# A change to a kernel

A Trainium2 kernel in raw Bass. Each change is traced through the code before it is run; then its result is given, and at the end why.

## The inputs

From the reference program:

~~~python
D_MODEL = 1024
BATCH = 1
SEQ = 256
DEPTH = 2
CONV_DIM = 512
CONV_WIDTH = 31
SB_HEADS = 8
SB_HEAD_DIM = 64
SB_DIM = SB_HEADS * SB_HEAD_DIM
SB_BLOCK = 128
GLA_HEADS = 4
GLA_DK = 128
GLA_DV = 128
GLA_KDIM = GLA_HEADS * GLA_DK
GLA_VDIM = GLA_HEADS * GLA_DV
GLA_GATE_RANK = 16
GLA_GATE_TAU = 16.0
GLA_CHUNK = 64
N_BRANCH = 3
IN_SIZES = (2 * CONV_DIM, 3 * SB_DIM, GLA_KDIM, GLA_KDIM, GLA_VDIM, GLA_VDIM, GLA_GATE_RANK, N_BRANCH * D_MODEL)
IN_COLS = 2 * CONV_DIM + 3 * SB_DIM + 2 * GLA_KDIM + 2 * GLA_VDIM + GLA_GATE_RANK + N_BRANCH * D_MODEL
D_FF = 2816
N_EXPERTS = 8
TOP_K = 2
D_FF_EXPERT = 3584
N_ADA = 6
EPS = 1e-6
kernel_name = 'hybrid_gated_conv_stickbreak_gla_moe'
_drawn_inputs = setup_inputs
def setup_inputs(seed: int = 0) -> dict:
    key = jax.random.key(seed)
    ks = iter(jax.random.split(key, 40))
    def nrm(shape, scale):
        return jax.random.normal(next(ks), shape, jnp.float32) * scale
    def gain(shape):
        return 1.0 + nrm(shape, 0.02)
    L = DEPTH
    ND = (DEPTH + 1) // 2
    NM = DEPTH // 2
    return {
        'x': nrm((BATCH, SEQ, D_MODEL), 1.0),
        'c': nrm((BATCH, D_MODEL), 1.0),
        'ada_w': nrm((L, D_MODEL, N_ADA * D_MODEL), 0.5 * D_MODEL ** -0.5),
        'ada_b': nrm((L, N_ADA * D_MODEL), 0.02),
        'mix_pre_g': gain((L, D_MODEL)),
        'mix_post_g': gain((L, D_MODEL)),
        'ffn_pre_g': gain((L, D_MODEL)),
        'ffn_post_g': gain((L, D_MODEL)),
        'w_in': nrm((L, D_MODEL, IN_COLS), D_MODEL ** -0.5),
        'gla_a2': nrm((L, GLA_GATE_RANK, GLA_KDIM), GLA_GATE_RANK ** -0.5),
        'gla_a_b': nrm((L, GLA_KDIM), 0.02),
        'conv_dw': nrm((L, CONV_WIDTH, CONV_DIM), CONV_WIDTH ** -0.5),
        'conv_dw_b': nrm((L, CONV_DIM), 0.02),
        'conv_ln_g': gain((L, CONV_DIM)),
        'conv_ln_b': nrm((L, CONV_DIM), 0.02),
        'gla_norm_g': gain((L, GLA_VDIM)),
        'w_conv_out': nrm((L, CONV_DIM, D_MODEL), CONV_DIM ** -0.5),
        'w_sb_out': nrm((L, SB_DIM, D_MODEL), SB_DIM ** -0.5),
        'w_gla_out': nrm((L, GLA_VDIM, D_MODEL), GLA_VDIM ** -0.5),
        'w_o': nrm((L, D_MODEL, D_MODEL), D_MODEL ** -0.5),
        'ffn_w_gate': nrm((ND, D_MODEL, D_FF), D_MODEL ** -0.5),
        'ffn_w_up': nrm((ND, D_MODEL, D_FF), D_MODEL ** -0.5),
        'ffn_w_down': nrm((ND, D_FF, D_MODEL), D_FF ** -0.5),
        'router_w': nrm((NM, D_MODEL, N_EXPERTS), D_MODEL ** -0.5),
        'moe_w_gate': nrm((NM, N_EXPERTS, D_MODEL, D_FF_EXPERT), D_MODEL ** -0.5),
        'moe_w_up': nrm((NM, N_EXPERTS, D_MODEL, D_FF_EXPERT), D_MODEL ** -0.5),
        'moe_w_down': nrm((NM, N_EXPERTS, D_FF_EXPERT, D_MODEL), D_FF_EXPERT ** -0.5),
    }
def setup_inputs(seed=0):
    import zlib
    import numpy as np
    out = dict(_drawn_inputs(seed))
    spreads = {}
    factors = {'mix_post_g': 2.83,
     'ffn_post_g': 4.062,
     'gla_a_b': 8.0,
     'conv_dw_b': 4.358,
     'conv_ln_g': 3.386,
     'gla_norm_g': 8.0}
    for name, (base, spread) in spreads.items():
        noise = np.random.default_rng([zlib.crc32(name.encode()), seed]).standard_normal(out[name].shape)
        drawn = base * np.exp(spread * noise) if base else spread * noise
        out[name] = __import__('jax').numpy.asarray(drawn.astype(out[name].dtype))
    for name, factor in factors.items():
        out[name] = (out[name] * factor).astype(out[name].dtype)
    return out
~~~

## The kernel

This version passes the check below. Parts that the changes do not touch are left out, as marked.

~~~python
from contextlib import ExitStack
import concourse.bass as bass
import numpy as np
from concourse import mybir
F32 = mybir.dt.float32
F32R = mybir.dt.float32r
I32 = mybir.dt.int32
U32 = mybir.dt.uint32
ALU = mybir.AluOpType
ACT = mybir.ActivationFunctionType
P = 128
D = 1024
T = 256
DEPTH = 2
KC = D // P
CONV = 512
TAPS = 31
SB_HEADS, SB_DH = 8, 64
GLA_HEADS, GLA_D = 4, 128
CH = 64
# ... lines 21 to 36 left out
O_GLA = O_SB + 3 * 512
O_LR = O_GLA + 4 * 512
O_GATES = O_LR + RANK
def z_columns():
    cols = [(CONV, False), (0, False), (CONV + 256, False), (256, False)]
    for part in range(3):
        cols += [(O_SB + 512 * part + 256 * h, part == 2) for h in range(2)]
    for part in range(4):
        cols += [(O_GLA + 512 * part + 256 * h, part == 2) for h in range(2)]
    cols += [(O_GATES + 256 * u, False) for u in range(G_UNITS)]
    return cols
def plan():
    units = [("ada", 0, 0, k) for k in range(KC)]
    for layer in range(DEPTH):
# ... lines 51 to 57 stand in the diff
        if layer == 0:
            later = [("ada", 1, g, k) for g in range(3) for k in range(KC)]
            for t in range(PAIRS + 1):
                if t < PAIRS:
                    units += [("gate", 0, t, 0)] + later[:1] + [("up", 0, t, 0)] + later[1:2]
                    later = later[2:]
                if t:
                    units += [("down", 0, t - 1, 0)] + later[:1]
                    later = later[1:]
    return units
PLAN = plan()
N_UNITS = len(PLAN)
W_UNITS = [u for u in PLAN if u[0] != "ada"]
# ... lines 71 to 76 stand in the diff
        if u[0] == "z" and u[2] < 28:
            own = (0, 1, 2)
            if u[2] == 0:
                last[2] = w - 1
        elif u[0] in ("z", "out"):
            own = (0, 1)
        else:
            own = (0, 1, 3)
            if u[:1] + u[2:3] == ("wo", 0):
                last[3] = w - 1
        slot[u] = min(own, key=lambda i: last[i])
        freed[u] = last[slot[u]] + 1
        last[slot[u]] = w
    return slot, freed
# ... lines 91 to 95 left out
for _name, _n in (("mix_pre_g", 8), ("mix_post_g", 8), ("ffn_pre_g", 8), ("ffn_post_g", 8),
                  ("ada_b", 48), ("gla_a_b", 4), ("conv_dw_b", 4), ("conv_ln_g", 4),
                  ("conv_ln_b", 4), ("gla_norm_g", 4), ("conv_dw", 4 * TAPS)):
# ... lines 99 to 103 left out
A_H = A_X + 2048
A_GATES = A_H + 2048
A_Y = A_GATES + 6144
YW = TAPS - 1 + T
# ... lines 108 to 125 left out
def program(nc, x_t, vecs, glr_w, a2, router, stream, experts, out_t):
    with ExitStack() as ctx:
        def sb(name, shape, dt=F32):
            return ctx.enter_context(nc.sbuf_tensor(name, shape, dt))
        def sem(name):
            return ctx.enter_context(nc.semaphore(name))
# ... lines 132 to 139 left out
        bank = [ctx.enter_context(nc.psum_tensor(f"bank{i}", [P, 512], F32)) for i in range(8)]
        WB = bank[0:3]
        Z = bank[3:5]
        O = bank[5:7]
        M = bank[7]
# ... lines 145 to 170 left out
        ypad = area(A_Y, 4, YW)
        sq, sk, sv = area(A_SQ, 4, T), area(A_SK, 4, T), area(A_SV, 2, 512)
        gq, gk, gv, gg = area(A_GQ, 4, T), area(A_GK, 4, T), area(A_GV, 2, 512), area(A_GG, 4, T)
        conv_acc, conv_tmp = area(A_H, 4, T), area(A_H + 1024, 4, T)
# ... lines 175 to 190 left out
        SH_M, SC_M, G_M, SH_F, SC_F, G_F, A_M, P_M, A_F, P_F = range(10)
        def vec(layer, name):
            at, n = VECS[name]
            at += C_VEC + V_LAYER * layer
            return ar[:, at:at + n]
# ... lines 196 to 242 left out
        ada_summed, ada_reduced, mods_ready = sem("ada_summed"), sem("ada_reduced"), sem("mods_ready")
# ... lines 244 to 252 left out
        la_ready, la_read, soft_ready = sem("log_a_ready"), sem("log_a_read"), sem("softplus_ready")
        cum_ready, exp_ready, dec_ready = sem("cumulated"), sem("exponentials_ready"), sem("decayed_ready")
        ke_ready, sc_ready, ke_copied, sc_copied = (sem("k_end_turned"), sem("gla_scores_ready"),
                                                    sem("k_end_copied"), sem("gla_scores_copied"))
        sc_masked, ds_ready, st_ready = sem("gla_scores_masked"), sem("d_state_ready"), sem("states_ready")
        go_ready, go_copied, gs_ready = sem("gla_o_ready"), sem("gla_o_copied"), sem("gla_sums_ready")
        gr_ready = sem("gla_roots_ready")
        conv_done, mean_ready, mean_copied, centred = (sem("conv_done"), sem("conv_mean_ready"),
                                                       sem("conv_mean_copied"), sem("conv_centred"))
        cv_squared, var_ready, cv_root, cv_scaled = (sem("conv_squared"), sem("conv_var_ready"),
                                                   sem("conv_root_ready"), sem("conv_scaled"))
        cv_silu, gg_silu, gates_ready = sem("conv_silu_ready"), sem("gg_silu_ready"), sem("gates_ready")
        a_split, c_split, s_split = sem("conv_split"), sem("gla_split"), sem("merged_split")
        merged_pair, merged_hi = sem("merged_pair"), sem("merged_high")
# ... lines 267 to 273 stand in the diff
        moe_consts = sem("moe_constants_written")
        sel_ready, sel_turned = sem("selection_ready"), sem("selection_turned")
        gathered, xe_hi_done, xe_split = sem("gathered"), sem("expert_input_high"), sem("expert_input_split")
        silu_done, act_done, turned = sem("silu_done"), sem("act_done"), sem("act_turned")
        ae_hi_done, ae_split = sem("act_high"), sem("act_split")
        ye_copied, scattered, moe_added = sem("expert_y_copied"), sem("scattered"), sem("moe_added")
        sel_zeroed, sel_w_ready = sem("selection_zeroed"), sem("weighted_selection_ready")
        block = ctx.enter_context(nc.Block())
        def mixer_units(layer):
            return [u for u in W_UNITS if u[1] == layer and u[0] in ("z", "out", "wo")]
        def mixer_place(u):
            return mixer_units(u[1]).index(u)
        BANKS = {}
        used = [0] * 7
# ... lines 288 to 301 left out
        def wait_read(eng, u):
            for b, before in BANKS[u]:
                eng.wait_ge(bank_read[b], before + 1)
# ... lines 305 to 318 left out
        def _(sp):
            def load(n, value, src):
                sp.wait_ge(released, value)
                sp.dma_start(raw[:, n % RAW, :], src).then_inc(loaded[n % RAW], 16)
# ... lines 323 to 337 left out
                        load(N_UNITS + s, step * EU + q * RAW + (N_UNITS + s - RAW + 1),
                             experts[bass.ds(expert * EU + q * RAW + s, 1), :, :].rearrange(
                                 "a p n -> p (a n)"))
            with sp.Fori(0, N_EXP) as g:
                expert_step(g, g)
            over_steps(sp, expert_step)
            sp.wait_ge(x_updated, 2 * DEPTH * KC)
            sp.dma_start(out_t, x).then_inc(stored, 16)
            sp.wait_ge(stored, 16)
        @block.gpsimd
        def _(pool):
            pool.memset(neg, -1.0).then_inc(consts, 1)
            pool.memset(ones, 1.0).then_inc(consts, 1)
            pool.memset(ar[:, C_EPS:C_EPS + 8], EPS).then_inc(consts, 1)
            pool.wait_ge(consts, 3)
            pool.affine_select(l_neg, neg, [[-1, P]], ALU.is_ge, 0.0, 0, 1).then_inc(consts, 1)
            pool.affine_select(ident, ones, [[-1, P]], ALU.is_equal, 0.0, 0, 1).then_inc(consts, 1)
            for layer in range(DEPTH):
                if layer:
                    pool.wait_ge(ada_reduced, 6)
                    pool.wait_ge(ff_split, PAIRS)
# ... lines 359 to 364 stand in the diff
                        pool.wait_ge(sp_ready, layer * SB_HEADS + i + 1)
                        pool.affine_select(s, s, [[0, 2], [1, P]], ALU.is_gt, 0.0, 0, -1).then_inc(sp_masked, 1)
                    if i:
                        e = stick_e[(i - 1) % 2][:, :, 0:P]
                        pool.wait_ge(att_ready, layer * SB_HEADS + i)
                        pool.affine_select(e, e, [[0, 2], [1, P]], ALU.is_gt, 0.0, 0, -1).then_inc(att_masked, 1)
                pool.wait_ge(sc_copied, 2 * (layer + 1))
                both = area(A_GQ, 8, P)
                pool.affine_select(both, both, [[0, 8], [1, P]], ALU.is_ge, 0.0, 0, -1).then_inc(pool_step, 1)
                pool.wait_ge(pool_step, layer + 1)
                pool.memset(both[0:CH, :, CH:P], 0.0).then_inc(sc_masked, 1)
            pool.wait_ge(c_split, DEPTH)
            pool.dma_start(router_sb, router).then_inc(router_loaded, 16)
            pool.iota(iota, [[1, P]], 0, 0, allow_small_or_imprecise_dtypes=True).then_inc(moe_consts, 1)
            pool.iota(iota8, [[1, 8]], 0, 0, allow_small_or_imprecise_dtypes=True).then_inc(moe_consts, 1)
            pool.affine_select(tril, ones, [[1, P]], ALU.is_gt, 0.0, 0, -1).then_inc(moe_consts, 1)
        @block.scalar
        def _(act):
            steps, norms = [0], [0]
            def link(ins):
                steps[0] += 1
                ins.then_inc(act_step, 1)
                act.wait_ge(act_step, steps[0])
            def write_hi(u):
                slot = POS[u] % RAW
                act.wait_ge(loaded[slot], 16 * (POS[u] // RAW + 1))
                if FREED[u]:
                    act.wait_ge(consumed, FREED[u])
                act.activation(w_hi[SLOT[u]], raw[:, slot, :], ACT.Copy).then_inc(hi_written, 1)
# ... lines 394 to 422 left out
            neg_b = area(C_DEC, 16)[:, 0:4]
            def evacuate(layer, i, u):
                if u[0] == "z" and i in (0, 2):
                    if i == 2:
                        wait_read(act, ("z", layer, 1, 0))
                    copy_unit(u, sig, ACT.Sigmoid)
                elif u[0] == "z" and 4 <= i < 10:
                    part, h = divmod(i - 4, 2)
                    to = sv[:, :, 256 * h:256 * h + 256] if part == 2 else (sq, sk)[part][:, 2 * h:2 * h + 2, :]
                    copy_unit(u, to, scale=SB_DH ** -0.5 if part == 0 else 1.0)
                elif u[0] == "z" and 10 <= i < Z_UNITS:
                    part, h = divmod(i - 10, 2)
                    to = gv[:, :, 256 * h:256 * h + 256] if part == 2 else \
                        (gq, gk, None, gg)[part][:, 2 * h:2 * h + 2, :]
# ... lines 437 to 444 stand in the diff
                elif u[0] == "wo":
                    if i == 36:
                        act.wait_ge(s_split, 4 * (layer + 1))
                    q = i - 36
                    act.wait_ge(consumed, WPOS[u] + 1)
                    act.activation(squares[:, 2 * q:2 * q + 2, :], two(bank[BANKS[u][0][0]]),
                                   ACT.Square).then_inc(norm_squares, 1)
                    copy_unit(u, y[:, 2 * q:2 * q + 2, :])
            def stick_ln(layer, hh):
                n = layer * SB_HEADS + hh
                e = flat(stick_e[hh % 2])
                act.wait_ge(z_ready, n + 1)
                if hh >= 2:
# ... lines 458 to 466 left out
            def log_a(layer, half):
# ... lines 468 to 470 left out
                for k in range(2):
                    h = 2 * half + k
                    act.activation(cum[:, h, :], M[:, T * k:T * k + T], ACT.Abs,
                                   bias=vec(layer, "gla_a_b")[:, h:h + 1]).then_inc(la_read, 1)
                    act.activation(gap[:, h, :], M[:, T * k:T * k + T], ACT.Relu,
                                   bias=neg_b[:, h:h + 1], scale=-1.0).then_inc(la_read, 1)
            def hook(layer, i):
                if i == 1:
# ... lines 479 to 488 left out
                    act.activation(neg_b, vec(layer, "gla_a_b"), ACT.Copy, scale=-1.0).then_inc(lr_copied, 1)
# ... lines 490 to 498 left out
                if i == 21:
                    log_a(layer, 1)
                    act.wait_ge(la_read, 8 * (layer + 1))
# ... lines 502 to 528 left out
                if i == 28:
                    act.wait_ge(centred, layer + 1)
                    act.activation(conv_tmp, conv_acc, ACT.Square).then_inc(cv_squared, 1)
# ... lines 532 to 534 left out
                if i == 30:
                    act.wait_ge(cv_scaled, layer + 1)
                    for c in range(4):
                        act.activation(conv_tmp[:, c, :], conv_acc[:, c, :], ACT.Silu,
                                       bias=vec(layer, "conv_ln_b")[:, c:c + 1],
                                       scale=vec(layer, "conv_ln_g")[:, c:c + 1]).then_inc(cv_silu, 1)
# ... lines 541 to 545 left out
                    b = {31: 1, 32: 0, 34: 2}[i]
                    g = gates[:, 8 * b:8 * b + 8, :]
                    act.activation(g, g, ACT.Sigmoid).then_inc(gates_ready, 1)
                if i in (36, 37):
                    merged_high(layer, i - 36)
            def mixer_norms(layer):
                norm()
                norm_x(2 * layer + 1)
                shift(layer, SH_F, 2 * layer + 2, split_too=(layer == 0))
            act.wait_ge(vec_loaded, 16)
            act.activation(cond, ar[:, C_VEC + DEPTH * V_LAYER:C_VEC + N_VEC], ACT.Silu).then_inc(cond_ready, 1)
            act.wait_ge(consts, 5)
            act.wait_ge(x_loaded, 16)
# ... lines 559 to 566 stand in the diff
                if layer == 0:
                    for i, u in enumerate(FFN_UNITS):
                        if i < LAG:
                            evacuate(layer, 38 + i, units[38 + i])
                        write_hi(u)
                        if i >= LAG:
                            b = FFN_UNITS[i - LAG]
                            if b[0] == "gate":
                                if b[2] >= 2:
                                    act.wait_ge(ff_split, b[2] - 1)
                                copy_unit(b, silu_g[b[2] % 2], ACT.Silu)
                        if i == 1:
                            mixer_norms(layer)
                else:
                    for i in (38, 39):
                        evacuate(layer, i, units[i])
# ... lines 583 to 629 left out
        def _(dve):
            steps, norms = [0], [0]
            def link(ins):
                steps[0] += 1
                ins.then_inc(dve_step, 1)
# ... lines 635 to 642 left out
            def add_ada(u):
# ... lines 644 to 646 left out
                acc = ada_acc[layer, g]
                w = raw[:, n % RAW, :]
                if k == 0:
                    if (layer, g) == (0, 1):
                        dve.wait_ge(ada_reduced, 1)
                    ins = dve.tensor_scalar(acc, w, cond[:, 0:1], None, ALU.mult)
                else:
                    ins = dve.scalar_tensor_tensor(acc, w, cond[:, k:k + 1], acc, ALU.mult, ALU.add)
                ins.then_inc(released, 1)
# ... lines 656 to 658 left out
            def finish_mods(layer, g):
                dve.wait_ge(ada_reduced, 3 * layer + g + 1)
                at = C_MOD + 80 * layer + 16 * g
                link(dve.tensor_tensor(ar[:, at:at + 16], M[:, 16 * g:16 * g + 16],
                                       vec(layer, "ada_b")[:, 16 * g:16 * g + 16], ALU.add))
                if g == 0:
                    ins = dve.scalar_tensor_tensor(mod(layer, A_M), mod(layer, SC_M), 1.0,
                                                   vec(layer, "mix_pre_g"), ALU.add, ALU.mult)
                elif g == 1:
                    ins = dve.tensor_tensor(mod(layer, P_M), mod(layer, G_M), vec(layer, "mix_post_g"), ALU.mult)
                else:
                    link(dve.tensor_tensor(mod(layer, P_F), mod(layer, G_F), vec(layer, "ffn_post_g"), ALU.mult))
                    ins = dve.scalar_tensor_tensor(mod(layer, A_F), mod(layer, SC_F), 1.0,
                                                   vec(layer, "ffn_pre_g"), ALU.add, ALU.mult)
                ins.then_inc(mods_ready, 1)
                dve.wait_ge(mods_ready, 3 * layer + g + 1)
            def split(hi, lo, src, done, value):
                link(dve.tensor_copy(hi, src))
                dve.tensor_tensor(lo, src, f32(hi), ALU.subtract).then_inc(done, 1)
# ... lines 678 to 682 left out
            def norm_in(layer, a, count, split_too=True):
                if count > 1:
                    reciprocal_rms()
                for c in range(KC + 2):
                    if c < KC:
                        dve.scalar_tensor_tensor(hf[:, c, :], x[:, c, :], mod(layer, a)[:, c:c + 1], rs,
                                                 ALU.mult, ALU.mult).then_inc(h_scaled, 1)
# ... lines 690 to 693 left out
            def norm_out(src, layer, p, count):
                reciprocal_rms()
                for c in range(KC + 1):
                    if c < KC:
                        steps[0] += 1
                        dve.scalar_tensor_tensor(src[:, c, :], src[:, c, :], mod(layer, p)[:, c:c + 1], rs,
                                                 ALU.mult, ALU.mult).then_inc(dve_step, 1)
                    if c:
                        dve.wait_ge(dve_step, steps[0] - (c < KC))
                        dve.tensor_tensor(x[:, c - 1, :], x[:, c - 1, :], src[:, c - 1, :],
                                          ALU.add).then_inc(x_updated, 1)
                dve.wait_ge(x_updated, KC * count)
            def glu(layer, h):
                u = ("z", layer, 2 * h + 1, 0)
                wait_read(dve, ("z", layer, 2 * h, 0))
                dve.wait_ge(consumed, WPOS[u] + 1)
                dve.wait_ge(pad_zeroed, layer + 1)
                b, before = BANKS[u][0]
                dve.tensor_tensor(ypad[:, 2 * h:2 * h + 2, TAPS - 1:YW], two(bank[b]), sig,
# ... lines 713 to 721 stand in the diff
                            ins = dve.tensor_scalar(acc, src, w, vec(layer, "conv_dw_b")[:, c:c + 1],
                                                    ALU.mult, ALU.add)
                        else:
                            dve.wait_ge(conv_taps, taps_done[c])
                            ins = dve.scalar_tensor_tensor(acc, src, w, acc, ALU.mult, ALU.add)
                        ins.then_inc(conv_taps, 1)
                        tap_count[0] += 1
                        taps_done[c] = tap_count[0]
            tap_count = [0]
            def stick_sp(layer, hh):
                n = layer * SB_HEADS + hh
                dve.wait_ge(ln_ready, n + 1)
                if hh >= 2:
                    dve.wait_ge(arg_ready, n - 1)
                dve.scalar_tensor_tensor(flat(stick_s[hh % 2]), Z[hh % 2][:, 0:384], 0.0,
                                         flat(stick_e[hh % 2]), ALU.max, ALU.add).then_inc(sp_ready, 1)
# ... lines 738 to 740 left out
            def gla_cum(layer):
                dve.wait_ge(soft_ready, layer + 1)
                link(dve.tensor_tensor(cum, cum, gap, ALU.add))
                for h in range(GLA_HEADS):
                    for c in range(4):
                        s = cum[:, h, CH * c:CH * c + CH]
                        ins = dve.tensor_tensor_scan(gap[:, h, CH * c:CH * c + CH], ones[:, 0:CH], s, 0.0,
                                                     ALU.mult, ALU.add)
                        ins.then_inc(scans, 1)
                dve.wait_ge(scans, 16 * (layer + 1))
# ... lines 751 to 754 left out
            def gla_decay(layer):
                dve.wait_ge(exp_ready, 3 * (layer + 1))
                link(dve.tensor_copy(area(C_DEC, 16), area(A_SV, 16, CH)[:, :, CH - 1]))
                link(dve.tensor_tensor(e_in, gq, e_in, ALU.mult))
                link(dve.tensor_tensor(gap, gk, gap, ALU.mult))
                dve.tensor_tensor(e_out, gk, e_out, ALU.mult).then_inc(dec_ready, 1)
            def gla_states(layer):
                for j in range(3):
                    src = (M, Z[0], Z[1])[j]
                    dve.wait_ge(ds_ready, 3 * layer + j + 1)
                    if j == 0:
                        ins = dve.tensor_copy(states[0], src[:, :])
                        link(ins)
                    else:
                        for h in range(GLA_HEADS):
                            c = P * h
                            ins = dve.scalar_tensor_tensor(states[j][:, c:c + P], states[j - 1][:, c:c + P],
                                                           decay[:, h, j:j + 1], src[:, c:c + P],
                                                           ALU.mult, ALU.add)
                            link(ins)
                dve.sem_inc(st_ready, 1)
            def gla_scale(layer):
                dve.wait_ge(gr_ready, 2 * (layer + 1))
                link(dve.reciprocal(gla_rs, gla_sq))
                for h in range(GLA_HEADS):
                    link(dve.scalar_tensor_tensor(gla_o[:, h, :], gla_o[:, h, :],
                                                  vec(layer, "gla_norm_g")[:, h:h + 1], gla_rs[:, h, :],
                                                  ALU.mult, ALU.mult))
            def merge(layer, i, u):
# ... lines 784 to 789 left out
                for j in range(2):
# ... lines 791 to 794 left out
                    dve.tensor_tensor(to, two(bank[bk]), g, ALU.mult).then_inc(bank_read[bk], 1)
# ... lines 796 to 799 left out
                for j in range(2):
                    q = 2 * half + j
                    bk, before = BANKS[u][j]
                    dve.wait_ge(bank_read[bk], before + 1)
                    m = merged[:, 2 * q:2 * q + 2, :]
                    ins = dve.tensor_tensor(m, m, gates[:, 8 * b + 2 * q:8 * b + 2 * q + 2, :], ALU.add)
                    if b == 2:
                        ins.then_inc(merged_pair, 1)
                    else:
                        link(ins)
            def hook(layer, i):
                if i == 1:
                    if layer == 0:
                        finish_mods(0, 0)
# ... lines 814 to 820 stand in the diff
                if i >= 14 and (i - 14) % 2 == 0 and (i - 14) // 2 < 4:
                    stick_out(layer, (i - 14) // 2)
                if i == 3:
# ... lines 824 to 833 stand in the diff
                if i == 21:
                    gla_cum(layer)
                if i == 22:
                    gla_decay(layer)
                if i == 25:
                    gla_states(layer)
                if i == 27:
                    gla_scale(layer)
                    dve.wait_ge(mean_copied, layer + 1)
                    dve.tensor_tensor(conv_acc, conv_acc, bcast(rt, 4), ALU.subtract).then_inc(centred, 1)
                if i == 29:
                    dve.wait_ge(centred, layer + 1)
                    dve.wait_ge(cv_root, layer + 1)
                    link(dve.reciprocal(rs, rt))
                    dve.tensor_tensor(conv_acc, conv_acc, bcast(rs, 4), ALU.mult).then_inc(cv_scaled, 1)
                if i == 30:
                    dve.wait_ge(consumed, WPOS["z", layer, 27, 0] + 1)
                    dve.wait_ge(cv_silu, 4 * (layer + 1))
                    split(br_hi[0], br_lo[0], conv_tmp, a_split, layer + 1)
                if i == 32:
                    dve.wait_ge(gg_silu, layer + 1)
                    link(dve.tensor_tensor(gla_o, gla_o, gg, ALU.mult))
# ... lines 856 to 863 left out
                    wait_read(dve, ("wo", layer, j, 0))
                norm_out(y, layer, P_M, 2 * layer + 1)
            dve.wait_ge(cond_ready, 1)
            order = iter(PLAN)
            def take(u):
                for v in order:
                    if v[0] == "ada":
                        add_ada(v)
                    else:
                        assert v == u
                        write_lo(u)
                        return
                    if v == first_group:
                        reciprocal_rms()
# ... lines 878 to 888 stand in the diff
                if layer == 0:
                    for i, u in enumerate(FFN_UNITS):
                        if i == 1:
                            mixer_out(layer)
                        take(u)
                        if i == 1:
                            norm_in(layer, A_F, 2 * layer + 2)
                        if i >= LAG and FFN_UNITS[i - LAG][0] == "up":
                            b = FFN_UNITS[i - LAG]
                            t = b[2]
                            wait_read(dve, ("gate", 0, t, 0))
                            dve.wait_ge(consumed, WPOS[b] + 1)
                            bk, before = BANKS[b][0]
                            dve.tensor_tensor(prod[t % 2], two(bank[bk]), silu_g[t % 2],
                                              ALU.mult).then_inc(bank_read[bk], 1)
                            dve.wait_ge(bank_read[bk], before + 1)
                            split(ff_hi[t % 2], ff_lo[t % 2], prod[t % 2], ff_split, t + 1)
                        for g, t in enumerate(ADA_TURN):
# ... lines 907 to 922 left out
            link(dve.tensor_scalar(prob[:, :, 0], prob[:, :, 1], 1.0, None, ALU.add))
            link(dve.reciprocal(prob[:, :, 0], prob[:, :, 0]))
            link(dve.tensor_tensor(prob[:, :, 1], prob[:, :, 1], prob[:, :, 0], ALU.mult))
            for t in range(2):
                link(dve.tensor_scalar(pick[:, t, :], iota8, index_f[:, t, 0:1], None, ALU.is_equal))
                link(dve.tensor_scalar(pick2[:, t, :], iota8, index_f[:, t, 1:2], None, ALU.is_equal))
                link(dve.tensor_scalar(comb[:, t, :], pick[:, t, :], prob[:, t, 0:1], None, ALU.mult))
                link(dve.scalar_tensor_tensor(comb[:, t, :], pick2[:, t, :], prob[:, t, 1:2],
                                              comb[:, t, :], ALU.mult, ALU.add))
                link(dve.tensor_tensor(pick[:, t, :], pick[:, t, :], pick2[:, t, :], ALU.add))
# ... lines 933 to 942 left out
            link(dve.tensor_tensor_scan(place8, ones[:, 0:8], over, 0.0, ALU.mult, ALU.add))
            link(dve.tensor_copy(list_f[:, 0:1], place8[:, 7:8]))
            for j in range(3):
                link(dve.scalar_tensor_tensor(hits, place8, float(j + 1), over, ALU.is_equal, ALU.mult))
                link(dve.tensor_tensor(hits, hits, iota8, ALU.mult))
# ... lines 948 to 951 left out
            link(dve.tensor_scalar(column_f[:, 8:11], list_f[:, 1:4], float(N_EXP), None, ALU.add))
# ... lines 953 to 963 left out
            def multiply(step, k, odd, t, rounds=0):
                dve.wait_ge(silu_done, step * FT + t + 1)
                dve.wait_ge(consumed, moe_unit(step, k, rounds)[3] + 1)
                dve.tensor_tensor(act_e[odd], bank[2 * odd + 1][:, :], silu_e[odd],
                                  ALU.mult).then_inc(act_done, 1)
# ... lines 969 to 973 left out
            def select(step, to, w, ready):
                column = dve.value_load(ints[0:1, bass.ds(step + 8, 1)], min_val=0, max_val=15)
                for t in range(2):
                    col = bass.ds(column + 16 * t, 1)
                    dve.tensor_scalar(to[:, P * t:P * t + P], iota, places_f[:, col], w[:, col],
                                      ALU.is_equal, ALU.mult).then_inc(ready, 1)
            def split_input(step, half):
                dve.wait_ge(gathered, step * 2 + half + 1)
                src = (bank[7], bank[4])[half]
                c = 512 * half
                dve.tensor_copy(xe_hi[:, c:c + 512], src[:, :]).then_inc(xe_hi_done, 1)
                dve.wait_ge(xe_hi_done, step * 2 + half + 1)
                dve.tensor_tensor(xe_lo[:, c:c + 512], src[:, :], f32(xe_hi[:, c:c + 512]),
                                  ALU.subtract).then_inc(xe_split, 1)
            def add_result(step):
                for p in range(4):
                    dve.wait_ge(scattered, step * 4 + p + 1)
                    to = moe_y[:, 512 * p:512 * p + 512]
                    dve.tensor_tensor(to, to, SCATTER[p][:, :], ALU.add).then_inc(moe_added, 1)
# ... lines 993 to 1020 left out
        def _(pe):
# ... lines 1022 to 1025 left out
            def reduce_mods(layer, g):
                pe.wait_ge(ada_summed, 3 * layer + g + 1)
                acc = ada_acc[layer, g]
                for c in range(16):
                    mm = pe.matmul(M[:, 16 * g + c:16 * g + c + 1], acc[:, P * c:P * c + P], ones[:, 0:1],
                                   start=True, stop=True)
                mm.then_inc(ada_reduced, 1)
# ... lines 1033 to 1047 left out
            def project(u, hi, lo, ready=None, before=0, chunks=1):
                s = begin(u)
                out = two(bank[BANKS[u][0][0]])
                for k in range(KC):
                    if ready is not None:
                        pe.wait_ge(ready, before + k // chunks + 1)
                    for c in range(2):
                        for n, (w, high) in enumerate(parts(u, s)):
# ... lines 1056 to 1060 left out
            def project_tokens(u, hi, lo):
                s = begin(u)
                out = two(bank[BANKS[u][0][0]])
                for t in range(2):
                    for k in range(KC):
                        for n, (w, high) in enumerate(parts(u, s)):
# ... lines 1067 to 1070 left out
            def project_branch(u, hi, lo):
                s = begin(u)
                for c in range(4):
                    out = two(bank[BANKS[u][c // 2][0]])
                    for k in range(4):
                        for n, (w, high) in enumerate(parts(u, s)):
# ... lines 1077 to 1080 left out
            def project_down(u):
# ... lines 1082 to 1084 left out
                for f in range(2):
                    for c in range(KC):
                        out = two(FB[c // 2])
                        for n, (w, high) in enumerate(parts(u, s)):
# ... lines 1089 to 1115 left out
                out = O[c % 2][p:p + 64, :]
                pe.matmul(out[:, 0:T], sv[:, 0, 64 * hh:64 * hh + 64], e[:, 0:T], start=True, stop=False,
                          skip_group_check=True)
                pe.matmul(out[:, P:T], sv[:, 1, 64 * hh:64 * hh + 64], e[:, T:T + P], start=False, stop=True,
                          skip_group_check=True).then_inc(o_ready, 1)
            def low_rank(layer):
                pe.wait_ge(lr_loaded, 32 * (layer + 1))
                pe.wait_ge(norm_root, norms[0])
                for k in range(KC):
                    mm = pe.matmul(M[0:RANK, 0:T], wglr[:, k, :], hf[:, k, :], start=(k == 0),
                                   stop=(k == KC - 1))
                mm.then_inc(lr_ready, 1)
            def log_a(layer, half):
                if half:
# ... lines 1130 to 1136 stand in the diff
                                   start=True, stop=True)
                mm.then_inc(la_ready, 1)
            def gla_turn(layer):
                pe.wait_ge(dec_ready, layer + 1)
                pe.wait_ge(o_split, 4 * (layer + 1))
                for t in range(2):
                    for h in range(GLA_HEADS):
                        mm = pe.transpose(Z[t][:, P * h:P * h + P], gap[:, h, P * t:P * t + P], ident)
                    mm.then_inc(ke_ready, 1)
                for t in range(2):
                    for h in range(GLA_HEADS):
                        mm = pe.matmul(O[t][:, P * h:P * h + P], e_out[:, h, P * t:P * t + P],
                                       e_in[:, h, P * t:P * t + P], start=True, stop=True)
                    mm.then_inc(sc_ready, 1)
# ... lines 1151 to 1156 stand in the diff
                        mm = pe.matmul((M, Z[0], Z[1])[j][:, P * h:P * h + P],
                                       ket[p:p + CH, 512 * t + P * h:512 * t + P * h + P],
                                       gv[p:p + CH, t, P * h:P * h + P], start=True, stop=True)
                    mm.then_inc(ds_ready, 1)
            def gla_out(layer):
                pe.wait_ge(st_ready, layer + 1)
                pe.wait_ge(sc_masked, layer + 1)
                for h in range(GLA_HEADS):
                    out = two(O[h // 2])[:, h % 2, :]
                    for t in range(2):
                        pe.matmul(out[:, P * t:P * t + P], gv[:, t, P * h:P * h + P],
                                  s_t[:, 512 * t + P * h:512 * t + P * h + P], start=(t == 0), stop=False,
                                  skip_group_check=True)
                    for j in range(1, 4):
                        mm = pe.matmul(out[:, CH * j:CH * j + CH], states[j - 1][:, P * h:P * h + P],
                                       e_in[:, h, CH * j:CH * j + CH], start=False, stop=(j == 3),
                                       skip_group_check=True)
                    if h % 2:
                        mm.then_inc(go_ready, 1)
            def gla_sums(layer):
                pe.wait_ge(go_copied, 4 * (layer + 1))
                for t in range(2):
                    pe.matmul((M, Z[0])[t][:, :], ones, area(A_ST + 512 * t, 512), start=True,
# ... lines 1180 to 1185 stand in the diff
            def hook(layer, i):
                if i == 0:
                    low_rank(layer)
# ... lines 1189 to 1196 stand in the diff
                if 0 <= i - 11 < SB_HEADS:
                    stick_sum(layer, i - 11)
                if 0 <= i - 10 < SB_HEADS:
                    if i == 10:
                        wait_read(pe, ("z", layer, 7, 0))
                    if i == 12:
                        wait_read(pe, ("z", layer, 9, 0))
                    stick_z(layer, i - 10)
                if i == 19:
                    log_a(layer, 0)
                if i == 20:
                    log_a(layer, 1)
                if i == 23:
                    gla_turn(layer)
# ... lines 1211 to 1214 left out
                if i == 26:
                    gla_sums(layer)
                    conv_sums(layer, conv_acc, conv_done, layer + 1, mean_ready)
                if i == 28:
                    conv_sums(layer, conv_tmp, cv_squared, layer + 1, var_ready)
# ... lines 1220 to 1222 left out
            for layer in range(DEPTH):
                if layer:
                    pe.wait_ge(mods_ready, 6)
                    norm_sums()
                    norm_sums()
                for i, u in enumerate(mixer_units(layer)):
# ... lines 1229 to 1250 left out
                if layer == 0:
                    for i, u in enumerate(FFN_UNITS):
# ... lines 1253 to 1258 left out
                        for g, t in enumerate(ADA_TURN):
                            if u == ("gate", 0, t, 0):
                                if g:
                                    pe.wait_ge(mods_ready, 3 + g)
# ... lines 1263 to 1288 left out
            def gate_up(step, k, b, half, rounds=0):
                s = moe_begin(step, k, rounds)
                for kk in range(4):
                    c = P * (4 * half + kk)
                    for n, (w, high) in enumerate(parts(None, s)):
# ... lines 1294 to 1298 left out
            def down(step, k, odd, half, t, first=False, last=False, rounds=0):
# ... lines 1300 to 1302 left out
                for f in range(2):
                    c = P * (2 * half + f)
                    for d in range(2):
                        for n, (w, high) in enumerate(parts(None, s)):
# ... lines 1307 to 1379 left out
def lay_out(inputs):
# ... lines 1381 to 1384 left out
    for layer in range(DEPTH):
        for name in VECS:
            if name == "conv_dw":
                w = f[name][layer].reshape(TAPS, 4, P)
                vecs.append(w.transpose(2, 1, 0).reshape(P, 4 * TAPS))
# ... lines 1390 to 1397 left out
    for n, (kind, layer, a, b) in enumerate(PLAN):
# ... lines 1399 to 1414 left out
    for e in range(N_EXP):
        def pair(w, t):
# ... lines 1417 to 1421 left out
        units = []
        for t in range(FT):
            units += pair(f["moe_w_gate"][0, e], t) + pair(f["moe_w_up"][0, e], t)
            if t:
                units += downs(t - 1)
        units += downs(FT - 1)
        experts[e] = units
# ... lines 1429 to 1452 left out
~~~

## The check

Each version is built for the chip and then run in the instruction-level simulator with its race detector on. The run must end, and the outputs must be finite and agree with the reference within bounds. A version can fail by a data race, a semaphore race, a deadlock, NaN or inf, wrong values, a read of memory that it has not written, or a refusal by the build. The simulator fills memory that was never written with NaN and refuses most reads of bytes that still belong to an earlier tile.

## Change 1, to the kernel above

~~~diff
--- before.py
+++ after.py
@@ -51,7 +51,7 @@
         later = [("ada", 0, g, k) for g in (1, 2) for k in range(KC)] if layer == 0 else []
         for u in range(Z_UNITS + G_UNITS):
             units.append(("z", layer, u, 0))
-            if later:
+            if later and (u < 9 or u % 2):
                 units.append(later.pop(0))
         units += [("out", layer, b, h) for b in (1, 0, 2) for h in range(2)]
         units += [("wo", layer, q, 0) for q in range(4)]
@@ -71,6 +71,10 @@
 N_W = len(W_UNITS)
 POS = {u: n for n, u in enumerate(PLAN)}
 WPOS = {u: n for n, u in enumerate(W_UNITS)}
+def ahead(i, n):
+    if i < 3:
+        return [i]
+    return [j for j in ((i, i + 1) if i == 3 else (i + 1,)) if j < n]
 def slots():
     slot, freed, last = {}, {}, [-1] * 4
     for w, u in enumerate(W_UNITS):
@@ -267,7 +271,7 @@
         y_copied, x_updated = sem("y_copied"), sem("x_updated")
         ff_split, down_copied = sem("ffn_split"), sem("ffn_down_copied")
         stored = sem("output_stored")
-        conv_taps, scans = sem("conv_taps"), sem("scans")
+        conv_taps, pool_taps, scans = sem("conv_taps"), sem("pool_conv_taps"), sem("scans")
         htok_turned, htok_copied = sem("h_turned"), sem("h_tok_copied")
         logits_done, gap_ready, exp_done = sem("logits_done"), sem("logit_gap_ready"), sem("router_exp_done")
         routed, counted, list_ready = sem("routed"), sem("tokens_counted"), sem("overflow_list_ready")
@@ -359,6 +363,18 @@
                 pool.dma_start(wglr, glr_w[layer]).then_inc(lr_loaded, 16)
                 pool.dma_start(a2_sb[0:RANK, :], a2[layer]).then_inc(lr_loaded, 16)
                 pool.memset(ypad[:, :, 0:TAPS - 1], 0.0).then_inc(pad_zeroed, 1)
+                wait_read(pool, ("z", layer, 3, 0))
+                for k in range(TAPS):
+                    for c in (2, 3):
+                        w = vec(layer, "conv_dw")[:, TAPS * c + k:TAPS * c + k + 1]
+                        src, acc = ypad[:, c, k:k + T], conv_acc[:, c, :]
+                        if k == 0:
+                            ins = pool.tensor_scalar(acc, src, w, vec(layer, "conv_dw_b")[:, c:c + 1],
+                                                     ALU.mult, ALU.add)
+                        else:
+                            pool.wait_ge(pool_taps, 2 * TAPS * layer + 2 * k + c - 3)
+                            ins = pool.scalar_tensor_tensor(acc, src, w, acc, ALU.mult, ALU.add)
+                        ins.then_inc(pool_taps, 1)
                 for i in range(SB_HEADS + 1):
                     if i < SB_HEADS:
                         s = stick_s[i % 2][:, :, 0:P]
@@ -437,8 +453,8 @@
                     copy_unit(u, to, scale=GLA_D ** -0.5 if part == 0 else 1.0)
                 elif u[0] == "z" and i >= Z_UNITS:
                     j = i - Z_UNITS
-                    if j == 0 and layer == 0:
-                        act.wait_ge(ada_reduced, 3)
+                    if j in (0, 4) and layer == 0:
+                        act.wait_ge(ada_reduced, 2 + j // 4)
                     if j == 8:
                         act.wait_ge(la_ready, 2 * layer + 2)
                     copy_unit(u, gates[:, 2 * j:2 * j + 2, :])
@@ -559,8 +575,9 @@
             norm_x(0)
             for layer in range(DEPTH):
                 units = mixer_units(layer)
-                for i, u in enumerate(units):
-                    write_hi(u)
+                for i in range(len(units)):
+                    for j in ahead(i, len(units)):
+                        write_hi(units[j])
                     if i >= LAG:
                         evacuate(layer, i - LAG, units[i - LAG])
                     hook(layer, i)
@@ -713,9 +730,9 @@
                                   ALU.mult).then_inc(bank_read[b], 1)
                 dve.wait_ge(bank_read[b], before + 1)
             taps_done = {}
-            def taps(layer, pair, k0, k1):
-                for k in range(k0, min(k1, TAPS)):
-                    for c in (2 * pair, 2 * pair + 1):
+            def taps(layer, k0, k1):
+                for k in range(k0, k1):
+                    for c in (0, 1):
                         w = vec(layer, "conv_dw")[:, TAPS * c + k:TAPS * c + k + 1]
                         src, acc = ypad[:, c, k:k + T], conv_acc[:, c, :]
                         if k == 0:
@@ -814,7 +831,7 @@
                     norm_in(layer, A_M, 2 * layer + 1)
                 if layer == 0 and i == 12:
                     finish_mods(0, 1)
-                if layer == 0 and i == 19:
+                if layer == 0 and i == 24:
                     finish_mods(0, 2)
                 if 0 <= i - 11 < SB_HEADS:
                     stick_sp(layer, i - 11)
@@ -824,10 +841,8 @@
                     glu(layer, 0)
                 if i == 5:
                     glu(layer, 1)
-                if 4 <= i < 15:
-                    taps(layer, 0, 3 * (i - 4), 3 * (i - 4) + 3)
-                if 15 <= i < 26:
-                    taps(layer, 1, 3 * (i - 15), 3 * (i - 15) + 3)
+                if 4 <= i < 26:
+                    taps(layer, TAPS * (i - 4) // 22, TAPS * (i - 3) // 22)
                 if i == 26:
                     dve.wait_ge(conv_taps, tap_count[0])
                     dve.sem_inc(conv_done, 1)
@@ -878,11 +893,12 @@
             first_group = ("ada", 0, 0, KC - 2)
             for layer in range(DEPTH):
                 units = mixer_units(layer)
-                for i, u in enumerate(units):
+                for i in range(len(units)):
                     if layer and i == 1:
                         dve.wait_ge(down_copied, 4)
                         norm_out(y, 0, P_F, 2 * layer)
-                    take(u)
+                    for j in ahead(i, len(units)):
+                        take(units[j])
                     if i >= LAG and units[i - LAG][0] == "out":
                         merge(layer, i - LAG, units[i - LAG])
                     hook(layer, i)
@@ -1130,7 +1146,7 @@
                     pe.wait_ge(la_read, 8 * layer + 4)
                 else:
                     pe.wait_ge(lr_copied, 2 * (layer + 1))
-                    pe.wait_ge(mods_ready, 3)
+                    pe.wait_ge(mods_ready, 2)
                 for k in range(2):
                     h = 2 * half + k
                     mm = pe.matmul(M[:, T * k:T * k + T], a2_sb[0:RANK, P * h:P * h + P], glr[0:RANK, :],
@@ -1151,6 +1167,7 @@
             def gla_states(layer):
                 pe.wait_ge(ke_copied, 2 * (layer + 1))
                 pe.wait_ge(la_read, 8 * (layer + 1))
+                pe.wait_ge(mods_ready, 3)
                 for j in range(3):
                     p, t = CH * (j % 2), j // 2
                     for h in range(GLA_HEADS):
@@ -1180,6 +1197,7 @@
                               stop=True).then_inc(gs_ready, 1)
             def conv_sums(layer, src, ready, value, done):
                 pe.wait_ge(ready, value)
+                pe.wait_ge(pool_taps, 2 * TAPS * (layer + 1))
                 for c in range(4):
                     mm = pe.matmul(Z[1][:, 0:T], ones, src[:, c, :], start=(c == 0), stop=(c == 3))
                 mm.then_inc(done, 1)
@@ -1189,8 +1207,8 @@
                 if layer == 0 and i == 10:
                     pe.wait_ge(lr_copied, 2)
                     reduce_mods(0, 1)
-                if layer == 0 and i == 17:
-                    pe.wait_ge(mods_ready, 2)
+                if layer == 0 and i == 22:
+                    pe.wait_ge(la_read, 8)
                     reduce_mods(0, 2)
                 if 0 <= i - 12 < SB_HEADS:
                     stick_o(layer, i - 12)
~~~

### Trace

1. Hunks in order.
 - `plan`: the sixteen layer 0 ada units follow z0 to z8, then only odd z units.
 - `ahead`: new index helper.
 - `pool_taps`: new semaphore.
 - Pool: conv chunks 2 and 3; reads `ypad`, `vec`; writes `conv_acc`.
 - ACT gates: wait `ada_reduced` 2 at j=0 and 3 at j=4.
 - ACT and DVE: weights written one unit ahead.
 - DVE `taps`: chunks 0 and 1 only, over i=4..25.
 - `finish_mods(0, 2)`: hook 19 to 24.
 - PE: `log_a` waits `mods_ready` 2; `gla_states` waits 3; `conv_sums` waits `pool_taps`; `reduce_mods(0, 2)` moves to hook 22 behind `la_read` 8.

2. Plan. u=0..8 pops nine units, and u=9,11,13,15,17,19,21 pops seven, so sixteen in all. Group 1 ends after z7 and group 2 after z21. DVE passes the last one inside `take(z22)`, in trip 21. PE asks for `ada_summed` 3 at hook 22, and for 2 at hook 10 (DVE trip 7). Both sums can arrive.

3. `ahead` with n=40 (18 z, 12 gates, 6 out, 4 wo). i=0,1,2 give themselves; i=3 gives 3 and 4; i=20 gives 21; i=38 gives 39; i=39 gives nothing. Every unit appears once and in order, so `assert v == u` holds. z3 reuses z0's slot and needs z0 consumed, and `norm_in` already ran at hook 1.

4. Can the early write wait on work that the same queue issues later? With three slots, trip i writes i+1 after unit i-2 is consumed. Reading LAG as 2, z4 in trip 3 needs z1 consumed, with no dependence on `glu`. z7 in trip 6 needs z4, whose bank was z1's, read by `glu(0)` at DVE hook 3. That is earlier.

5. Two-slot zone. z25, z26, z27 sit in slots 1, 2, 0. z28 takes slot 1 (freed 26), z29 slot 0 (freed 28), and the out units alternate 1, 0 up to unit 35 in slot 0. Trip 28 needs z27, behind PE hook 26, which needs DVE hook 26 and earlier ACT copies. Trip 30 writes 31 after z29, behind PE hook 28 and so ACT hook 28. These are past. Unit 34 needs unit 32, hence `a_split` from DVE hook 30; also past.

6. wo units. wo0: slot 1, freed 35. wo1: slot 0, freed 36. wo2: slot 3 (`last[3] = w - 1`), freed 36. wo3: slot 1, freed 37, written in trip 38. wo3 therefore needs wo0 consumed, which needs the whole merged split. The last merge is DVE trip 37 and ACT's `merged_high` is at hooks 36 and 37, all before trip 38. The DVE low half of that split is in left-out lines; a placement at hook 38 would hang, and nothing printed puts it there.

7. Out banks. DVE trip 36 takes wo1 and needs unit 35 consumed before `merge(34)` issues. That hangs only if unit 35 shares a bank with unit 34. Each out unit has two banks and `used = [0] * 7` covers seven, but the assignment is left out. It stays an open risk.

8. Pool start. `wait_read(pool, ("z", layer, 3, 0))` is met by `glu(1)`'s multiply. That multiply follows `consumed` past z3 and `pad_zeroed`, so the `ypad` body and pad have both landed. `glu(0)`, which fills chunks 0 and 1, is not read by Pool. `vec` was loaded before ACT's `cond_ready`, which DVE waited for. All names exist in the enclosing scope.

9. `conv_acc` lies at `A_H`, where `hf` appears to live. Is overwriting chunks 2 and 3 at trip 5 instead of 15 too early? PE's `low_rank` reads `hf` at hook 0, before z1; the splits that read it feed z0. `consumed` past z3 follows both. Layer 1 repeats that order.

10. Pool chain. k=0: c=2 makes 1, c=3 makes 2. k=1: c=2 waits 1, c=3 waits 2. k=15, c=2 waits 29, after 30 prior instructions. k=30: c=2 waits 59, c=3 waits 60; final 62. Layer 1 waits 62+1 first, final 124. Chunk c at k-1 is instruction 2(k-1)+c-1 = 2k+c-3, exactly the waited value. One in-order engine raises the semaphore, and each Q7 core stays on its own partitions.

11. Consumers. PE waits `pool_taps` 62*(layer+1) before reading `conv_acc`. DVE's subtraction waits `mean_copied`, which follows that PE sum; the in-place scaling is later still. `silu_g` over `ypad` is later too. Pool's next `affine_select` waits are only delayed, and `glu` needs nothing from them, so no cycle forms.

12. Pool legality. The operands are fp32 SBUF tensors with [P,1] scalars, with no PSUM. The Trainium skill's GPSIMD page allows elementwise work there as merely slower, but does not say whether the two-operator `scalar_tensor_tensor` form is accepted. This is a build risk without a closing line.

13. DVE taps. i=4: 0 to 1. i=15: 31*11//22=15 to 31*12//22=16. i=25: 29 to 31. The ranges abut, giving 62 instructions per layer; `tap_count` follows the count, and `conv_done` at 26 still follows all of DVE's taps.

14. Bank M. `reduce_mods(0, 1)` writes columns 16..31 at hook 10, and DVE reads them at hook 12. `log_a` half 0 then waits `mods_ready` 2, so those columns are free. Half 1 waits `la_read` 4. `reduce_mods(0, 2)` waits `la_read` 8: four from each half, all ACT reads of M. DVE reads columns 32..47 at hook 24, and `gla_states` writes M only after `mods_ready` 3. `gla_turn` between them uses Z and O. No conflict on M remains.

15. Cycle through hook 24? DVE hook 24 needs PE hook 22, which needs ACT hook 21 and DVE trip 21. PE's `gla_states`, between hooks 23 and 25, waits for DVE hook 24, which does not wait for it. The group 2 vectors are FFN values, so the delay harms no reader.

16. Gates. Gate j covers floats 512j of the area; j=0..3 fill 2048, the size of one `ada_acc`. The waits 2 and 3 fit group 1 at the base and group 2 at +2048. Group 0 and 1 sharing a buffer fits DVE's wait `ada_reduced` 1 too. The addresses are left out. ACT evacuates z22 in trip 24 while PE's hook 22 needs only ACT hook 21, so the wait resolves.

17. Weighing. No printed line yields a fault. The riskiest new access is Pool's early write of `conv_acc` chunks 2 and 3, closed at the front by `wait_read(pool, ("z", layer, 3, 0))` and behind by PE's `pool_taps` wait. What remains is Pool's acceptance of the instruction, the out-bank rotation, and the accumulator addresses. The forecast is a pass.

Verdict before the run: it passes the check (chance of passing: 77 in 100).

### Result

The version was refused by the build.

~~~text
ValueError: I-347: Engine Pool is invalid for TensorScalarPtr instruction. Must be DVE. A scalar_tensor_tensor runs only on the Vector engine (DVE), and the compiler refuses the program. Use nc.vector.scalar_tensor_tensor
  line 1468, in kernel: program(nc, **args)
  line 351, in program: @block.gpsimd
  line 376, in _: ins = pool.scalar_tensor_tensor(acc, src, w, acc, ALU.mult, ALU.add)
~~~

## Trying a fix

Step 12 named this risk. I-347 refuses `pool.scalar_tensor_tensor` at line 376, which every tap after `k == 0` issues. Pool needs `tensor_scalar` and `tensor_tensor` through scratch; `conv_tmp` is next used at hook 28. The waits and total (122 per layer) must follow.

~~~diff
--- before.py
+++ after.py
@@ -366,5 +366,6 @@
                 wait_read(pool, ("z", layer, 3, 0))
                 for k in range(TAPS):
-                    for c in (2, 3):
+                    for j in range(4 if k else 2):
+                        c = 2 + j % 2
                         w = vec(layer, "conv_dw")[:, TAPS * c + k:TAPS * c + k + 1]
                         src, acc = ypad[:, c, k:k + T], conv_acc[:, c, :]
@@ -373,6 +374,9 @@
                                                      ALU.mult, ALU.add)
                         else:
-                            pool.wait_ge(pool_taps, 2 * TAPS * layer + 2 * k + c - 3)
-                            ins = pool.scalar_tensor_tensor(acc, src, w, acc, ALU.mult, ALU.add)
+                            pool.wait_ge(pool_taps, (4 * TAPS - 2) * layer + 4 * k - 3 + j)
+                            if j < 2:
+                                ins = pool.tensor_scalar(conv_tmp[:, c, :], src, w, None, ALU.mult)
+                            else:
+                                ins = pool.tensor_tensor(acc, acc, conv_tmp[:, c, :], ALU.add)
                         ins.then_inc(pool_taps, 1)
                 for i in range(SB_HEADS + 1):
@@ -1192,4 +1196,5 @@
                         mm.then_inc(go_ready, 1)
             def gla_sums(layer):
+                pe.wait_ge(pool_taps, (4 * TAPS - 2) * (layer + 1))
                 pe.wait_ge(go_copied, 4 * (layer + 1))
                 for t in range(2):
@@ -1198,5 +1203,5 @@
             def conv_sums(layer, src, ready, value, done):
                 pe.wait_ge(ready, value)
-                pe.wait_ge(pool_taps, 2 * TAPS * (layer + 1))
+                pe.wait_ge(pool_taps, (4 * TAPS - 2) * (layer + 1))
                 for c in range(4):
                     mm = pe.matmul(Z[1][:, 0:T], ones, src[:, c, :], start=(c == 0), stop=(c == 3))
~~~

Pool then issues no `scalar_tensor_tensor`. Product and sum of one chunk lie two instructions apart, and each waits for the instruction two before it, which covers the sum, the scratch and its reuse. The totals are 122 and 244. The main risk is a left-out tile sharing `conv_tmp` before hook 26; the wait added to `gla_sums` covers only work after it. A later build stage might also refuse Pool's pointer-scalar `tensor_scalar`. A pass is likelier than not. Chance of passing: 73 in 100.

The patched version passed the check.

The build accepts `tensor_scalar` and `tensor_tensor` on Pool here, and the run with `conv_tmp` as scratch passes in the simulator; it was not run on a chip. The patch removes the refused instruction and keeps chunks 2 and 3 on Pool. The wait added to `gla_sums` guessed at left-out lines. It was not tested alone and may be more order than needed.

## Why change 1 failed

An instruction form must be one that its engine accepts; the rule for `scalar_tensor_tensor` comes from the build's message. Before the change all the conv taps were issued by `dve`, so the rule was met. The added loop's k=0 form, `pool.tensor_scalar` with two [P,1] scalars, builds. No semaphore value or address takes part in the refusal.

On a chip. The build refuses this version, so no program exists and nothing reaches a chip.

The trace in hindsight. Step 12 visited the right instruction and then left it as "a build risk without a closing line". Step 17 still opened with "No printed line yields a fault" and forecast a pass at 77. A page that prices elementwise work on GPSIMD was taken as near enough to permission for each instruction form, although its measured elementwise example is a `tensor_tensor` add.

The printed code held a hint. Every other printed `scalar_tensor_tensor`, for example in `add_ada`, `norm_in`, `norm_out`, `stick_sp`, `gla_states` and the tap loop, is issued on `dve`. The printed Pool work of the passing kernel is `memset`, `affine_select`, `iota` and `dma_start`. That does not prove the rule, but it made the new opcode on Pool the weakest point of the change.

The patched version keeps the rest of the schedule, including the moved reductions and the early weight writes, and passed the check with it.

To carry over. When work moves from one engine to another, check each instruction form by itself against what the new engine accepts: here `scalar_tensor_tensor` is refused on Pool, while `tensor_scalar` with [P,1] scalars and `tensor_tensor` build. A statement that Pool can do elementwise work does not settle it.
